# A change to a kernel

A Trainium2 kernel in raw Bass for eight cores. Each change is traced through the code before it is run; then its result is given, and at the end why.

## The inputs

From the reference program:

~~~python
D_MODEL = 1024
BATCH = 32
SEQ = 256
DEPTH = 2
DEC_BATCH = 4
DEC_SEQ = 1024
PAST_LEN = 512
GRID_W = 64
QUERY_BLOCK = 128
ROPE_THETA = 10000.0
EPS = 1e-6
DIFF_HEADS = 4
DIFF_QK = 32
DIFF_V = 64
GQA_HEADS = 4
GQA_KV_HEADS = 2
GQA_HEAD_DIM = 64
SSM_WIDTH = 256
SSM_GROUP = 16
SSM_GROUPS = SSM_WIDTH // SSM_GROUP
SSM_STATE = 64
MLA_HEADS = 4
MLA_Q_RANK = 192
MLA_KV_RANK = 128
MLA_NOPE = 64
MLA_ROPE = 32
MLA_V = 64
MIX_WIDTH = DIFF_HEADS * DIFF_V + GQA_HEADS * GQA_HEAD_DIM + SSM_WIDTH + MLA_HEADS * MLA_V
IN_SIZES = (DIFF_HEADS * 2 * DIFF_QK, DIFF_HEADS * 2 * DIFF_QK, DIFF_HEADS * DIFF_V,
            GQA_HEADS * GQA_HEAD_DIM, GQA_KV_HEADS * GQA_HEAD_DIM, GQA_KV_HEADS * GQA_HEAD_DIM,
            SSM_WIDTH, MLA_Q_RANK, MLA_KV_RANK, MLA_ROPE)
IN_COLS = sum(IN_SIZES)
D_FF = 4 * D_MODEL
N_MOD = 6
F32 = jnp.float32
def setup_inputs(seed: int = 0) -> dict:
    key = jax.random.key(seed)
    ks = iter(jax.random.split(key, 64))
    L, G, P, C = DEPTH, SSM_GROUPS, SSM_STATE, SSM_GROUP
    def nrm(shape, scale=1.0):
        return jax.random.normal(next(ks), shape, F32) * scale
    def gain(shape):
        return 1.0 + nrm(shape, 0.02)
    return {
        'x_prompt': nrm((BATCH, SEQ, D_MODEL)),
        'x_sample': nrm((DEC_BATCH, DEC_SEQ, D_MODEL)),
        'cache_diff_k': nrm((DEC_BATCH, L, PAST_LEN, DIFF_HEADS, 2 * DIFF_QK)),
        'cache_diff_v': nrm((DEC_BATCH, L, PAST_LEN, DIFF_HEADS, DIFF_V)),
        'cache_gqa_k': nrm((DEC_BATCH, L, PAST_LEN, GQA_KV_HEADS, GQA_HEAD_DIM)),
        'cache_gqa_v': nrm((DEC_BATCH, L, PAST_LEN, GQA_KV_HEADS, GQA_HEAD_DIM)),
        'cache_mla_ckv': nrm((DEC_BATCH, L, PAST_LEN, MLA_KV_RANK)),
        'cache_mla_krope': nrm((DEC_BATCH, L, PAST_LEN, MLA_ROPE)),
        'state_ssm_re': nrm((DEC_BATCH, L, 2, G, P), 0.3),
        'state_ssm_im': nrm((DEC_BATCH, L, 2, G, P), 0.3),
        'c': nrm((DEC_BATCH, D_MODEL)),
        'c_ctx': nrm((D_MODEL,)),
        'norm1_g': gain((L, D_MODEL)),
        'norm2_g': gain((L, D_MODEL)),
        'w_ada': nrm((L, D_MODEL, N_MOD * D_MODEL), 0.5 * D_MODEL ** -0.5),
        'b_ada': nrm((L, N_MOD * D_MODEL), 0.02),
        'w_in': nrm((L, D_MODEL, IN_COLS), D_MODEL ** -0.5),
        'w_out': nrm((L, MIX_WIDTH, D_MODEL), MIX_WIDTH ** -0.5),
        'diff_lq1': nrm((L, DIFF_QK), 0.1),
        'diff_lk1': nrm((L, DIFF_QK), 0.1),
        'diff_lq2': nrm((L, DIFF_QK), 0.1),
        'diff_lk2': nrm((L, DIFF_QK), 0.1),
        'diff_subln_g': gain((L, DIFF_V)),
        'gqa_qn_g': gain((L, GQA_HEAD_DIM)),
        'gqa_kn_g': gain((L, GQA_HEAD_DIM)),
        'ssm_a_re': -0.5 + nrm((L, 2, G, P), 0.01),
        'ssm_a_im': math.pi * jnp.arange(P, dtype=F32) + nrm((L, 2, G, P), 0.01),
        'ssm_log_dt': jax.random.uniform(next(ks), (L, 2, G), F32, math.log(1e-3), math.log(1e-1)),
        'ssm_b_re': nrm((L, 2, G, P, C), (2 * C) ** -0.5),
        'ssm_b_im': nrm((L, 2, G, P, C), (2 * C) ** -0.5),
        'ssm_c_re': nrm((L, 2, G, C, P), (2 * P) ** -0.5),
        'ssm_c_im': nrm((L, 2, G, C, P), (2 * P) ** -0.5),
        'ssm_d': nrm((L, SSM_WIDTH)),
        'ssm_w_glu': nrm((L, SSM_WIDTH, 2 * SSM_WIDTH), SSM_WIDTH ** -0.5),
        'mla_qn_g': gain((L, MLA_Q_RANK)),
        'mla_kvn_g': gain((L, MLA_KV_RANK)),
        'mla_w_uq': nrm((L, MLA_Q_RANK, MLA_HEADS * (MLA_NOPE + MLA_ROPE)), MLA_Q_RANK ** -0.5),
        'mla_w_ukv': nrm((L, MLA_KV_RANK, MLA_HEADS * (MLA_NOPE + MLA_V)), MLA_KV_RANK ** -0.5),
        'mlp_w1': nrm((L, D_MODEL, D_FF), D_MODEL ** -0.5),
        'mlp_w2': nrm((L, D_FF, D_MODEL), D_FF ** -0.5),
        'final_norm_g': gain((D_MODEL,)),
    }
~~~

## The kernel

This version passes the check below. Parts that the changes do not touch are left out, as marked.

~~~python
import math
import numpy as np
import concourse.bass as bass
import concourse.mybir as mybir
from concourse.bass_utils import run_bass_kernel_spmd
F32 = mybir.dt.float32
BF16 = mybir.dt.bfloat16
AF = mybir.ActivationFunctionType
ALU = mybir.AluOpType
AX = mybir.AxisListType
MUL, ADD, SUB, MAX, MIN = ALU.mult, ALU.add, ALU.subtract, ALU.max, ALU.min
D = 1024
EPS = 1e-6
TWO_PI = 2.0 * math.pi
MAGIC = 12582912.0
TURN = 6.283185
LAM_INIT = [0.8 - 0.6 * math.exp(-0.3 * l) for l in range(2)]
SC_D, SC_G, SC_M = 32 ** -0.5, 64 ** -0.5, 96 ** -0.5
GELU_A = 2.0 * math.sqrt(2.0 / math.pi)
SET_EXP = "natural_log_exp_and_others"
SET_SIN = "trig_and_small"
C_N1, C_N2, C_ADA, C_KVN, C_QN, C_GK, C_GQ, C_SUB, C_ALL = 0, 8, 16, 64, 65, 67, 68, 69, 70
TILES = ("dk0", "dk1", "gk", "ckv", "cq6", "cq7", "gq0", "gq1", "dq0", "dq1")
RING = 4
class Count:
    def __init__(self, nc, name, book, step=1):
        self.sem = nc.alloc_semaphore(name)
        self.name = name
        self.step = step
        self.value = 0
        self.at = book.setdefault(name, {})
        self.asked = book.setdefault("asked", {})
    def mark(self, key):
        self.value += self.step
        self.at[key] = self.value
        return self.sem, self.step
    def of(self, key):
        self.asked[(self.name, key)] = 1
        return self.sem, self.at.get(key, 1)
class Seen:
    def __init__(self):
        self.value = {}
    def new(self, *pairs):
        out = []
        for count, key in pairs:
            sem, val = count.of(key)
            if self.value.get(count.name, 0) < val:
                self.value[count.name] = val
                out.append((sem, val))
        return out
NORMS = {("n1", 0): 0, ("n2", 0): 1, ("n1", 1): 2, ("n2", 1): 3, ("fin", 1): 4}
def nrm_no(tag, l, g, c):
    return NORMS[(tag, l)] * 24 + g * 8 + c
# ... lines 54 to 69 left out
    def put(slot, stage, t, g):
        out.append((slot, rank[stage], stage, t, g))
# ... lines 72 to 107 left out
        elif t in ("gk", "gq0", "gq1"):
# ... lines 109 to 129 left out
HEADS = {("diff", p, j): (dict(e=4 * p + j, o=4 * p + 2 + j, ke=2 * p, ko=2 * p + 1, v=p, sc=SC_D), ("d", p, j))
         for p in range(2) for j in range(2)}
HEADS.update({("gqa", i): (dict(e=8 + 2 * i, o=9 + 2 * i, ke=4 + i, ko=4 + i, v=2 + i, sc=SC_G), ("m", 2 + i, 0)) for i in range(2)})
HEADS.update({("mla", i): (dict(e=12 + 2 * i, o=13 + 2 * i, ke=6 + 2 * i, ko=7 + 2 * i, v=4 + i, sc=SC_M), ("m", 6 + i, 0))
              for i in range(2)})
HEAD_ORDER = [("mla", 0), ("mla", 1), ("diff", 0, 0), ("diff", 0, 1), ("diff", 1, 0), ("diff", 1, 1), ("gqa", 0), ("gqa", 1)]
def attention_units():
    out = []
    for n in range(16):
        out.append((n // 8,) + HEADS[HEAD_ORDER[n % 8]])
        if n % 2:
            out.append((2,) + HEADS[HEAD_ORDER[n // 2]])
    return out
UNITS = attention_units()
STEPS = [(u, k) for u, (g, _, _) in enumerate(UNITS) for k in range(12 if g < 2 else 2)]
LAST = {u: i for i, (u, k) in enumerate(STEPS)}
LAST_LATENT = max(i for i, (u, k) in enumerate(STEPS) if UNITS[u][2][1] >= 6)
def pair_of(u):
    g, _, dst = UNITS[u]
    first = u if dst[2] == 0 else max(v for v in range(u) if UNITS[v][0] == g and UNITS[v][2] == ("d", dst[1], 0))
    same = [v for v in range(first) if UNITS[v][2][0] == "d" and UNITS[v][2][2] == 1 and (UNITS[v][0] == 2) == (g == 2)]
    before = [v for v in range(u) if UNITS[v][2][0] == "d" and UNITS[v][2][2] == 1]
    return first, (same[-1] if same else None), (before[-1] if before else None)
def attention_work(ada):
    work = {}
    def put(name, engine, length, after, rank):
        work[name] = (engine, length, after, rank)
    for u, (g, _, dst) in enumerate(UNITS):
        pre = [("pv", LAST[u])]
        if u >= 2:
            pre += [("un", u - 2)] + ([("dif", u - 2)] if UNITS[u - 2][2][0] == "d" and UNITS[u - 2][2][2] == 1 else [])
        put(("ce", u), "dve", 1.4, pre, 0)
        put(("co", u), "dve", 1.4, [("ce", u)], 0)
        put(("ral", u), "act", 0.66, [("co", u)], 1)
        put(("rae", u), "act", 0.64, [("ral", u)], 1)
        end = [("rae", u)]
        if dst[0] == "m":
            put(("un", u), "pool", 1.45, end, 1)
            continue
        first, same, before = pair_of(u)
        if dst[2] == 0:
            put(("un", u), "pool", 1.45, end + ([("dout", same)] if same is not None else []), 1)
            continue
        put(("un", u), "pool", 1.45, end + [("un", first)], 1)
        put(("dif", u), "dve", 0.75, [("un", u)], 2)
        put(("dsq", u), "dve", 0.69, [("dif", u)] + ([("dsum", before)] if before is not None else []), 2)
        put(("dsum", u), "pe", 0.25, [("dsq", u)] + ([("dout", before)] if before is not None else []), 1)
        put(("drl", u), "act", 0.7, [("dsum", u)], 0)
        put(("dre", u), "act", 0.64, [("drl", u)], 0)
        put(("dout", u), "dve", 0.75, [("dre", u)], 2)
    for gp in range(8):
        old = [("HP", gp - 1, 0), ("HP", gp - 1, 1), ("yg", gp - 1), ("scan", gp - 1, 1), ("y", gp - 1, 1)] if gp else []
        put(("dec", gp), "dve", 0.65, old[3:4], 2)
        for d in range(2):
            put(("S", gp, d), "pe", 0.55, [("prm", gp)] + old[d:d + 1], 1)
            put(("T", gp, d), "dve", 1.3, [("S", gp, d)], 0)
            put(("W", gp, d), "pool", 1.05, [("T", gp, d)], 0)
# ... lines 187 to 218 left out
GAP = 0.2
FREES = dict(S="T", y="ys", dsum="drl", z2="z2c", z1="zout", ada="adac")
def attention_orders(ada):
# ... lines 222 to 227 left out
    main = [("score", 0), ("score", 1)]
    for i in range(len(STEPS)):
        main += ([("score", i + 2)] if i + 2 < len(STEPS) else []) + [("pv", i)]
    exps = [("exp", i) for i in range(len(STEPS))]
    aside = {"pe": True, "act": True}
    bank = None
    def end_of(x):
        if x in ended:
            return ended[x]
        if x[0] == "prm":
            return max(end_of(("y", x[1] - 2, 1)), end_of(("HT", x[1] - 2, 1)), end_of(("yg", x[1] - 3)) if x[1] > 2 else 0.0) + 8.0
        if x[0] == "ygT":
            return end_of(("yg", 7)) + 23.0
        if x[0] == "tile":
            return end_of(("adai", x[1])) + 6.0
        return never
    def start_of(x):
# ... lines 245 to 248 left out
        elif x[0] == "pv":
            u, k = STEPS[x[1]]
            after = [("exp", x[1])]
            if k == 0 and u:
                after += [("ce", u - 1)] + ([("co", u - 2)] if u > 1 else [])
        else:
            after = work[x][2]
        return max([end_of(y) + GAP for y in after], default=0.0)
    def bank_free(x, now):
        if bank is None or x == ("y", bank[1], 1):
            return True
        return end_of(bank) + GAP <= now
# ... lines 261 to 292 left out
BUILD = ["ld", "dt", "adt", "arg", "mag", "red", "sin", "pow", "cf", "gin"]
# ... lines 294 to 296 left out
def build_program():
    book = {}
    _emit(book)
    nc = _emit(book)
    for name, key in book["asked"]:
        assert key in book[name], (name, key)
    return nc
def _emit(book):
    nc = bass.Bass("TRN2", target_bir_lowering=False, dynamic_dma_scratch_size=4096)
    pe, act, dve, pool, sp = nc.tensor, nc.scalar, nc.vector, nc.gpsimd, nc.sync
    sPE, sACT, sDVE, sPOOL, sSP = Seen(), Seen(), Seen(), Seen(), Seen()
    def din(name, shape):
        return nc.dram_tensor(name, list(shape), F32, kind="ExternalInput").ap()
    def dout(name, shape):
        return nc.dram_tensor(name, list(shape), F32, kind="ExternalOutput").ap()
# ... lines 312 to 352 left out
    xpark = nc.dram_tensor("xpark", [128, 3, 8, 512], F32).ap()
    u_dr = nc.dram_tensor("u_dr", [2, 2, 128, 8, 192], BF16).ap()
    y_dr = nc.dram_tensor("y_dr", [2, 2, 128, 8, 192], BF16).ap()
    prm_dr = nc.dram_tensor("prm_dr", [2, 8, 128, 2048], BF16).ap()
    tab_dr = nc.dram_tensor("tab_dr", [2, 8, 128, 2, 2, 192], F32).ap()
    def sb(name, shape, dt):
        return nc.alloc_sbuf_tensor(name, list(shape), dt)
# ... lines 360 to 362 left out
    Hr = sb("Hr", [128, 8 * 1536], BF16)
    Xr = sb("Xr", [128, 3 * 8 * 512], F32)
    Ur = sb("Ur", [128, 2 * 1536], BF16)
    Nr = sb("Nr", [128, 2048], F32)
# ... lines 367 to 386 left out
    Ht = Hr[:, :].rearrange("p (c n) -> p c n", c=8)
    Xt = Xr[:, :].rearrange("p (g c n) -> p g c n", g=3, c=8)
    def f32v(t, off, n):
        return t[:, off // 4: off // 4 + n]
    def bfx(off, n):
        return Xr[:, off // 4: off // 4 + n // 2].bitcast(BF16)
    sqn = [Nr[:, i * 256:(i + 1) * 256].bitcast(BF16) for i in range(2)]
    tn = [Nr[:, 512 + i * 512: 1024 + i * 512] for i in range(2)]
# ... lines 395 to 406 left out
    wo = [Kr[:, 12288 + i * 1024: 12288 + (i + 1) * 1024].rearrange("p (c n) -> p c n", c=8) for i in range(8)]
    rope = Xr[:, 0:4096].rearrange("p (r n) -> p r n", r=4)
    ring = [bfx(16384 + i * 2048, 1024).rearrange("p (c n) -> p c n", c=8) for i in range(RING)]
    sqi = [bfx(24576 + i * 1024, 512) for i in range(3)]
    ri = [f32v(Xr, 27648 + i * 2048, 512) for i in range(2)]
    ckvp = bfx(31744, 512)
    ti = [[bfx(32768 + i * 2048 + k * 1024, 512) for k in range(2)] for i in range(2)]
    zi = [f32v(Xr, 36864 + i * 2048, 512) for i in range(2)]
    raw = [f32v(Xr, 40960 + i * 2048, 512) for i in range(2)]
    cqn = [bfx(45056 + i * 1024, 512) for i in range(2)]
    ckvn = [bfx(47104 + i * 1024, 512) for i in range(2)]
    prm = [bfx(i * 7168, 2048) for i in range(2)]
    tab = [f32v(Xr, i * 7168 + 4096, 768).rearrange("p (d r n) -> p d r n", d=2, r=2) for i in range(2)]
    Ug = bfx(16384, 3072).rearrange("p (g n) -> p g n", g=16)
    ygT = bfx(16384, 3072).rearrange("p (i s k) -> p i s k", i=2, s=8)
    yraw = f32v(Xr, 47104, 384).rearrange("p (r n) -> p r n", r=2)
    yt = sb("yt_sb", [128, 2, 192], F32)[:, :, :]
    wk = [[f32v(Xr, 22528 + d * 4608 + i * 1536, 384).rearrange("p (r n) -> p r n", r=2) for i in range(3)]
          for d in range(2)]
    glu_t = [f32v(Xr, 22528 + i * 2048, 512) for i in range(2)]
    HP = [bfx(14336 + d * 768, 384).rearrange("p (r n) -> p r n", r=2) for d in range(2)]
    pT = [bfx(32768 + i * 2048, 1024) for i in range(3)]
    Db = [f32v(Xr, 38912, 512), Ur[:, 2048:3072].bitcast(F32)]
    Ob = [f32v(Xr, 40960, 512), f32v(Xr, 45056, 512)]
    O1[0] = f32v(Xr, 43008, 512)
    dsq = Nr[:, 1792:2048].bitcast(BF16)
    aT = Kr[:, 0:12288].rearrange("p (j n) -> p j n", j=8)
    wbuf = [Vr[:, i * 4096:(i + 1) * 4096] for i in range(4)]
    rl = [Vr[:, 16384 + i * 512: 16384 + (i + 1) * 512] for i in range(4)]
    def qf(off, n):
        return Qr[:, off // 2: off // 2 + 2 * n].bitcast(F32)
    def qb(off, n):
        return Qr[:, off // 2: off // 2 + n]
    b_sa = qf(0, 48).rearrange("p (r q) -> p r q", r=3)
    b_B = qf(192, 512).rearrange("p (r q c) -> p r q c", r=2, q=16)
    b_C = qf(2240, 512).rearrange("p (r q c) -> p r q c", r=2, q=16)
    b_e = qf(4288, 384).rearrange("p (a q s) -> p a q s", a=3, q=16)
    b_mag = qf(5824, 384)
    b_k = qf(7360, 129)
    b_pw = qf(7876, 768).rearrange("p (r a q s) -> p r a q s", r=2, a=3, q=16)
    b_Bb = qf(10948, 512).rearrange("p (r q c) -> p r q c", r=2, q=16)
    b_cf = qf(12996, 256).rearrange("p (n q) -> p n q", n=16)
    b_id = qf(14020, 128)
    b_tri = qf(14532, 256).rearrange("p (d n) -> p d n", d=2)
    b_sd = qf(15556, 16)
    NT = 384 + 2064
    b_trig = [Kr[:, 0:4 * NT].bitcast(F32).rearrange("p (r n) -> p r n", r=2), qf(15620, 2 * NT).rearrange("p (r n) -> p r n", r=2)]
    b_tab = [t[:, :, 384:NT].rearrange("p r (q k) -> p r q k", q=16) for t in b_trig]
    def quad(off):
        return qf(off, 512).rearrange("p (q s c) -> p q s c", q=4, s=8)
# ... lines 457 to 465 left out
    PP = [nc.alloc_psum_tensor(f"pp{b}", [128, 1024], F32) for b in range(4)]
    def bank(b):
        return PP[b // 2][:, (b % 2) * 512:(b % 2) * 512 + 512]
    hold = {b: [] for b in range(8)}
    def C(name, step=1):
        return Count(nc, name, book, step)
    pe_ada, pe_nrm, pe_in, pe_sec, pe_sc, pe_pv_c, pe_ax = [C("pe_" + n) for n in
                                                          ("ada", "nrm", "in", "sec", "sc", "pv", "ax")]
    pe_op, pe_w1, pe_w2, pe_sb = [C("pe_" + n) for n in ("op", "w1", "w2", "sb")]
    a_set, a_sq, a_r, a_h, a_in, a_ex, a_un, a_ax, a_rl, a_sb = [C("a_" + n) for n in
                                                                 ("set", "sq", "r", "h", "in", "ex", "un", "ax", "rl", "sb")]
    v_set, v_ada, v_t, v_h, v_in, v_un, v_ax, v_op, v_w1, v_w2, v_sb = [
        C("v_" + n) for n in ("set", "ada", "t", "h", "in", "un", "ax", "op", "w1", "w2", "sb")]
    g_set, g_vone, g_un, g_ax, g_sb = [C("g_" + n) for n in ("set", "vone", "un", "ax", "sb")]
# ... lines 480 to 493 left out
    def x_ready(tag, l, g, c):
        if tag == "n1" and l == 0:
            return (d_x[g], ("in", 0))
        if tag == "n2":
            return (v_op, (l, g, c))
        return (v_w2, (l - 1 if tag == "n1" else l, 3, g, c))
    def sq_buf(tag, l, c):
        return sq0[c] if (tag, l) == ("n1", 0) else sqn[c % 2]
    def r_buf(tag, l, g):
        return Nr[:, 0:512] if (tag, l, g) == ("n1", 0, 1) else rn
    def act_sq(tag, l, g, c):
        n = nrm_no(tag, l, g, c)
        first = (tag, l) == ("n1", 0)
        for w in sACT.new(x_ready(tag, l, g, c)):
            act.wait_ge(*w)
        if not first or g:
            for w in sACT.new((pe_nrm, n - 8 if first else n - 2)):
                act.wait_ge(*w)
        if tag == "n2" and g == 0 and c == 0:
            for w in sACT.new((d_fin, l)):
                act.wait_ge(*w)
        act.activation(out=sq_buf(tag, l, c), in_=Xt[:, g, c, :], func=AF.Square).then_inc(*a_sq.mark(n))
    def pe_sum(tag, l, g, c):
        n = nrm_no(tag, l, g, c)
        for w in sPE.new((a_sq, n), *(hold[7] if c == 0 else [])):
            pe.wait_ge(*w)
        pe.matmul(bank(7), lhsT=ones, rhs=sq_buf(tag, l, c), start=(c == 0), stop=(c == 7)).then_inc(*pe_nrm.mark(n))
        hold[7] = [(a_r, ("ln", n - c))]
# ... lines 522 to 536 left out
    BEFORE = {}
    def on_act(tag, l):
        return (tag, l) == ("n1", 0)
    def h_done(tag, l, g, c=7):
        return (a_h if on_act(tag, l) else v_h, nrm_no(tag, l, g, c))
# ... lines 542 to 547 left out
        def scaled(c):
            dve.scalar_tensor_tensor(out=tn[c % 2], in0=Xt[:, g, c, :], scalar=mod[:, l, j0 + 8 + c, cd:cd + 1],
                                     in1=r_buf(tag, l, g), op0=MUL, op1=MUL).then_inc(*v_t.mark(n0 + c))
        def shifted(c):
            for w in sDVE.new((v_t, n0 + c)):
                dve.wait_ge(*w)
            dve.tensor_scalar(Ht[:, c, g * 512:(g + 1) * 512], tn[c % 2], mod[:, l, j0 + c, cd:cd + 1], None,
                              op0=ADD).then_inc(*v_h.mark(n0 + c))
# ... lines 556 to 576 left out
    def act_h(tag, l, g):
        n0 = nrm_no(tag, l, g, 0)
        cd = 0 if g < 2 else 1
        j0 = 0 if tag == "n1" else 24
        for c in range(8):
            for w in sACT.new((v_t, n0 + c)):
                act.wait_ge(*w)
            act.activation(out=Ht[:, c, g * 512:(g + 1) * 512], in_=tn[c % 2], func=AF.Identity,
                           bias=mod[:, l, j0 + c, cd:cd + 1]).then_inc(*a_h.mark(n0 + c))
    def dve_fin(g):
        n0 = nrm_no("fin", 1, g, 0)
        for w in sDVE.new((a_r, ("r", n0))):
            dve.wait_ge(*w)
        for c in range(8):
            dve.scalar_tensor_tensor(out=Xt[:, g, c, :], in0=Xt[:, g, c, :], scalar=gfin[:, c:c + 1], in1=rn,
                                     op0=MUL, op1=MUL).then_inc(*v_t.mark(n0 + c))
    ADA = [[(0, n) for n in range(16, 48)] + [(1, n) for n in range(16)], [(1, n) for n in range(16, 48)]]
    def pe_ada_tile(w_tile, ps, first):
        for kc in range(8):
            ins = pe.matmul(ps, lhsT=w_tile(kc), rhs=csT[:, kc, :], start=(first and kc == 0), stop=(kc == 7),
                            skip_group_check=True)
        return ins
    def dve_scale(l, which):
        j = 8 if which == 0 else 32
        g0 = C_N1 if which == 0 else C_N2
        dve.scalar_tensor_tensor(out=mod[:, l, j:j + 8, :], in0=mod[:, l, j:j + 8, :], scalar=1.0,
                                 in1=cols[:, l, g0:g0 + 8].unsqueeze(2).to_broadcast([128, 8, 2]), op0=ADD,
                                 op1=MUL).then_inc(*v_ada.mark(("s", l, which)))
    def pw(r, a, j):
        return b_pw[:, r, a, 4 * j:4 * j + 4, :].unsqueeze(3).to_broadcast([128, 4, 8, 16])
    def bc(t, r, j):
        return t[:, r, 4 * j:4 * j + 4, :].unsqueeze(2).to_broadcast([128, 4, 8, 16])
    def sp_build(l, st):
        if st == "ld":
# ... lines 611 to 613 left out
            sp.dma_start(out=b_sa, in_=sa_d[l]).then_inc(*d_sa.mark((l, 0)))
            sp.dma_start(out=b_e.rearrange("p a q s -> p (a q s)"), in_=expo_d.to_broadcast([128, 384])).then_inc(*d_sa.mark((l, 1)))
            sp.dma_start(out=b_k, in_=kidx_d.to_broadcast([128, 129])).then_inc(*d_sa.mark((l, 2)))
            sp.dma_start(out=b_B, in_=sb_d[l]).then_inc(*d_bld.mark((l, 0)))
            sp.dma_start(out=b_C, in_=sc_d[l]).then_inc(*d_bld.mark((l, 1)))
# ... lines 619 to 663 left out
    def dve_build(l, st):
        for _ in dve_pieces(l, st):
            pass
    def dve_pieces(l, st):
        def chain(ins, key):
            ins.then_inc(*v_sb.mark((l, key)))
            return (v_sb, (l, key))
        def tt(key, out, a, b, op):
            return chain(dve.tensor_tensor(out=out, in0=a, in1=b, op=op), key)
# ... lines 673 to 863 left out
        def done(ins, key):
            key = (l, key) if isinstance(key, str) else (l,) + key
            ins.then_inc(*g_sb.mark(key))
            for w in sPOOL.new((g_sb, key)):
                pool.wait_ge(*w)
# ... lines 869 to 879 left out
            def half(t, g):
                return t[64 * g:64 * g + 64].rearrange("p q s c -> p q (s c)")
# ... lines 882 to 900 left out
    ORDER = inproj_order()
    EVS = ("EVKR", "EVN20", "EVN31", "EVR", "EVK20", "EVK31", "EVV01", "EVV23", "EV")
    QUERIES = ("cq", "gq0", "gq1", "dq0", "dq1")
    ON_DVE = ("EVR", "EVKR", "EVV01", "EVV23")
    def ev_on_dve(stage, t):
        return stage in ON_DVE or (stage == "EV" and t == "dq1")
    SECS = ("ONES", "COMB", "KCOMB", "UQR", "UQ20", "UQ31", "UCOMB", "UK20", "UK31", "UV01", "UV23")
    BANK = {}
# ... lines 909 to 911 left out
        elif s[0] in SECS:
            BANK[s] = 4 + sum(k[0] in SECS for k in BANK) % 4
    SQNO = {}
# ... lines 915 to 918 left out
    RNO, TNO, ZNO, WNO = {}, {}, {}, {}
# ... lines 920 to 928 left out
    SQAT = {v: k for k, v in SQNO.items()}
    RAT, TAT, ZAT, WAT = [{v: k for k, v in t.items()} for t in (RNO, TNO, ZNO, WNO)]
    LASTSEC = [s for s in ORDER if s[0] in SECS][-1]
    LASTM = [s for s in ORDER if s[0] == "M"][-1]
    LASTV = [s for s in ORDER if s[0] in ("N", "CAST", "T", "T0", "UT") or ev_on_dve(s[0], s[1])][-1]
    LASTA = [s for s in ORDER if s[0] in ("SQ", "RAW", "R") or (s[0] in EVS and not ev_on_dve(s[0], s[1]) and not (s[1] == "gk" and s[2] == 2))][-1]
    def VOUT(l):
        return [(d_vst[k], (l, 8 + k)) for k in range(4)]
    def kcols(g):
        return slice(0, 512) if g == 3 else slice(512 + g * 512, 1024 + g * 512)
    def src_bank(stage, t, g):
        if t == "cq":
            return BANK[({"EVR": "UCOMB" if g < 2 else "UQR", "UT": "UQR", "EVN20": "UQ20", "EVN31": "UQ31"}[stage], t, g)]
        if t == "kr":
            return BANK[("M", "cq7", g)] if stage in ("T0", "RAW") else BANK[("KCOMB", t, g)]
        if t == "ckv":
            return BANK[("U" + stage[2:], t, g)]
        if stage in ("T0", "RAW"):
            return BANK[("M", t, g)]
        return BANK[("COMB" if g < 2 else "M", t, g)]
# ... lines 949 to 976 left out
    def ev_from(l, stage, t, g):
        if t == "cq":
            return (pe_sec, (l, {"EVR": "UCOMB" if g < 2 else "UQR", "EVN20": "UQ20", "EVN31": "UQ31"}[stage], t, g))
        if t == "kr":
            return (pe_sec, (l, "KCOMB", t, g))
        if t == "ckv":
            return (pe_sec, (l, "U" + stage[2:], t, g))
        if t == "gk" and g == 2:
            return (v_in, (l, "N", t, g))
        return (pe_sec, (l, "COMB", t, g)) if g < 2 else (pe_in, (l, "M", t, g))
    def ev_key(l, stage, t, g):
        return (v_in if ev_on_dve(stage, t) else a_in, (l, stage, t, g))
# ... lines 989 to 1008 left out
    def act_early(l, g, parts="uv"):
# ... lines 1010 to 1014 left out
        for k in range(4 if "v" in parts else 0):
# ... lines 1016 to 1022 left out
            act.copy(V5[:, kt, 2:4, 0:3:2, :], ps[:, 256:384].rearrange("p (r d) -> p r d", r=2).unsqueeze(2)
                     .to_broadcast([128, 2, 2, 64])).then_inc(*a_in.mark((l, "v", k, g)))
    def sp_early(l, g):
        for k in range(4):
            for w in sSP.new((a_in, (l, "vs", k, g))):
                sp.wait_ge(*w)
            sp.dma_start(out=ndgv_d[l, 4 * g + k], in_=vst[k]).then_inc(*d_vst[k].mark((l, 4 * g + k)))
    def m_done(l, t, g):
        if t == "cq6":
            return [(v_in, (l, "N", "cq", g))]
        if t == "cq7":
            return [(v_in, (l, "N", "cq", g)), (a_in, (l, "RAW", "kr", g)), (v_in, (l, "T0", "kr", g))]
        if t in ("ckv", "gk", "gq0", "gq1"):
            return [(v_in, (l, "N", t, g))]
        out = [(a_in, (l, "RAW", t, g))] if t[0:2] == "dk" else []
        return out + ([(v_in, (l, "T0", t, g))] if g < 2 else [ev_key(l, "EV", t, g)])
    def sec_done(l, st, t, g):
        if st == "ONES":
            return [(a_in, (l, "LN", t, g))]
        if st == "UQR" and g < 2:
            return [(v_in, (l, "UT", t, g))]
        ev = {"COMB": "EV", "KCOMB": "EVKR", "UQR": "EVR", "UCOMB": "EVR", "UQ20": "EVN20", "UQ31": "EVN31"}.get(st) or "EV" + st[1:]
        return [ev_key(l, ev, t, g)]
# ... lines 1046 to 1232 left out
        def tile(n):
            if n >= RING:
                for w in sPOOL.new((pe_in, (l, "M", TILES[n - RING], 2))):
                    pool.wait_ge(*w)
            pool.dma_start(out=ring[n % RING], in_=win_d[l, 2 + n]).then_inc(*d_ring[n % RING].mark((l, n)))
# ... lines 1238 to 1271 left out
    def obank(u, i):
        return 4 + (2 * u + i) % 3
    def keys_of(u, k):
        g = UNITS[u][0]
        if g < 2:
            return [(slice(k * 128, k * 128 + 128), k, slice(0, 512))]
        return [(slice(1536 + 256 * k + 128 * i, 1536 + 256 * k + 128 * i + 128), 12 + 2 * k + i, slice(256 * k, 256 * k + 256))
                for i in range(2)]
    def pe_score(l, i):
        u, k = STEPS[i]
        g, h, _ = UNITS[u]
        b0 = 2 * (i % 2)
        for w in sPE.new(*hold[b0]):
# ... lines 1285 to 1295 left out
    def pe_pv(l, i):
        u, k = STEPS[i]
        g, h, _ = UNITS[u]
        for w in sPE.new((a_ex, (l, i))):
            pe.wait_ge(*w)
# ... lines 1301 to 1314 left out
        if k == nk - 1:
            for e in range(2):
                hold[obank(u, e)] = [(v_un, (l, u, e))]
    def act_exp(l, i):
        u, k = STEPS[i]
        for w in sACT.new((pe_sc, (l, i)), *([(pe_pv_c, (l, i - 3))] if i >= 3 else [])):
            act.wait_ge(*w)
        act.activation(out=pT[i % 3], in_=PP[i % 2][:, :], func=AF.Exp, scale=UNITS[u][1]["sc"]).then_inc(*a_ex.mark((l, i)))
    def one_col():
        return epsc[:, 1:2]
    def act_aux(l, op):
        def link(key, out, src, func, waits, **kw):
            for w in sACT.new(*waits):
                act.wait_ge(*w)
            act.activation(out=out, in_=src, func=func, **kw).then_inc(*a_ax.mark((l,) + key))
        name, u = op[0], op[1]
        if name == "ral":
            link(op, Db[u % 2], Db[u % 2], AF.Ln, [(v_un, (l, u, 1))])
        elif name == "rae":
            link(op, Db[u % 2], Db[u % 2], AF.Exp, [(a_ax, (l, "ral", u))], scale=-1.0)
        elif name == "drl":
            before = pair_of(u)[2]
            link(op, R2, bank(7), AF.Ln, [(pe_ax, (l, "dsum", u))] + ([(v_un, (l, "dout", before))] if before is not None else []),
                 scale=1.0 / 64, bias=epsc[:, 0:1])
        elif name == "dre":
            link(op, R2, R2, AF.Exp, [(a_ax, (l, "drl", u))], scale=-0.5)
        elif name == "ye":
            link(op, yt, yt, AF.Exp, [(g_ax, (l, "yk", u))], scale=-1.0)
        elif name == "yl":
            link(op, yt, yt, AF.Ln, [(a_ax, (l, "ye", u))], bias=one_col())
        elif name == "yx":
            link(op, yt, yt, AF.Exp, [(a_ax, (l, "yl", u))], scale=-1.0)
        else:
            t = glu_t[op[1]]
            if name == "ze":
                link(op, t, t, AF.Exp, [(v_ax, (l, "z2c") + op[1:])], scale=-1.0)
            elif name == "zl":
                link(op, t, t, AF.Ln, [(a_ax, (l, "ze") + op[1:])], bias=one_col())
            elif name == "zx":
                link(op, t, t, AF.Exp, [(a_ax, (l, "zl") + op[1:])], scale=-1.0)
    def pe_aux(l, op):
        for w in sPE.new(*hold[7]):
            pe.wait_ge(*w)
        o = bank(7)
        if op[0] == "dsum":
            for w in sPE.new((v_un, (l, "dsq", op[1]))):
                pe.wait_ge(*w)
            ins = pe.matmul(o, lhsT=blk64, rhs=dsq, start=True, stop=True)
            hold[7] = [(a_ax, (l, "drl", op[1]))]
        elif op[0] == "S":
            _, gp, d = op
# ... lines 1366 to 1386 left out
        elif op[0] in ("z2", "z1"):
# ... lines 1388 to 1399 left out
            ins = pe_ada_tile(lambda kc: adab[n % 2][:, kc, :], o[:, 0:2], True)
            ins.then_inc(*pe_ada.mark(ADA[l][n]))
            hold[7] = [(v_ada, ADA[l][n])]
            return
        ins.then_inc(*pe_ax.mark((l,) + op))
    def unit_out(u):
        g, _, dst = UNITS[u]
        if dst[0] == "m":
            return Ht[:, dst[1], g * 512:(g + 1) * 512]
        return O1[g // 2] if dst[2] == 0 else Ob[u % 2]
    def dve_aux(l, op):
        def tt(out, a, b, o_):
            return dve.tensor_tensor(out=out, in0=a, in1=b, op=o_)
        if op[0] in ("ce", "co"):
            u = op[1]
            i = 0 if op[0] == "ce" else 1
            for w in sDVE.new((pe_pv_c, (l, LAST[u])), *([(g_un, (l, u - 2))] if u >= 2 else []),
                              *([(v_un, (l, "dif", u - 2))] if u >= 2 and UNITS[u - 2][2][0] == "d" and UNITS[u - 2][2][2] else [])):
                dve.wait_ge(*w)
            b = bank(obank(u, i))
            here, there = slice(64 * i, 64 * i + 64), slice(64 - 64 * i, 128 - 64 * i)
            dve.tensor_copy(Db[u % 2][here, :], b[there, :])
            dve.tensor_copy(Ob[u % 2][here, :], b[here, :]).then_inc(*v_un.mark((l, u, i)))
        elif op[0] == "dif":
            u = op[1]
            for w in sDVE.new((g_un, (l, u)), (g_un, (l, pair_of(u)[0]))):
                dve.wait_ge(*w)
            o1 = O1[UNITS[u][0] // 2]
            dve.scalar_tensor_tensor(out=o1, in0=Ob[u % 2], scalar=lam[:, l:l + 1], in1=o1, op0=MUL, op1=ADD).then_inc(
                *v_un.mark((l, "dif", u)))
        elif op[0] == "dsq":
            u = op[1]
            before = pair_of(u)[2]
            for w in sDVE.new((v_un, (l, "dif", u)), *([(pe_ax, (l, "dsum", before))] if before is not None else [])):
                dve.wait_ge(*w)
            o1 = O1[UNITS[u][0] // 2]
            tt(dsq, o1, o1, MUL).then_inc(*v_un.mark((l, "dsq", u)))
        elif op[0] == "dout":
            u = op[1]
            g, _, dst = UNITS[u]
            for w in sDVE.new((a_ax, (l, "dre", u))):
                dve.wait_ge(*w)
            dve.scalar_tensor_tensor(out=Ht[:, dst[1], g * 512:(g + 1) * 512], in0=O1[g // 2], scalar=cols[:, l, C_SUB:C_SUB + 1],
                                     in1=R2, op0=MUL, op1=MUL).then_inc(*v_un.mark((l, "dout", u)))
        elif op[0] == "dec":
            gp = op[1]
# ... lines 1446 to 1450 left out
        elif op[0] == "T":
# ... lines 1452 to 1454 left out
            S = bank(7)[:, 0:384].rearrange("p (r n) -> p r n", r=2)
            cs, sn = tab[gp % 2][:, d, 0, :], tab[gp % 2][:, d, 1, :]
            tt(wk[d][0], S, cs.unsqueeze(1).to_broadcast([128, 2, 192]), MUL)
            tt(wk[d][1][:, 0, :], S[:, 1, :], sn, MUL)
            dve.scalar_tensor_tensor(out=wk[d][1][:, 1, :], in0=S[:, 0, :], scalar=-1.0, in1=sn, op0=MUL, op1=MUL).then_inc(
# ... lines 1460 to 1472 left out
        elif op[0] == "HT":
# ... lines 1474 to 1476 left out
            G = wk[d][0]
            cs, sn = tab[gp % 2][:, d, 0, :], tab[gp % 2][:, d, 1, :]
            tt(wk[d][1], G, cs.unsqueeze(1).to_broadcast([128, 2, 192]), MUL)
            tt(wk[d][2][:, 0, :], G[:, 1, :], sn, MUL)
            dve.scalar_tensor_tensor(out=wk[d][2][:, 1, :], in0=G[:, 0, :], scalar=-1.0, in1=sn, op0=MUL, op1=MUL).then_inc(
# ... lines 1482 to 1492 left out
        elif op[0] == "zout":
            _, f, g = op
            for w in sDVE.new((pe_ax, (l, "z1", f, g)), (a_ax, (l, "zx", f, g))):
                dve.wait_ge(*w)
            tt(Ht[:, 4 + f, g * 512:(g + 1) * 512], bank(7), glu_t[f], MUL).then_inc(*v_ax.mark((l, "zout", f, g)))
        elif op[0] == "adac":
            tl, n = ADA[l][op[1]]
            for w in sDVE.new((pe_ada, (tl, n))):
                dve.wait_ge(*w)
            dve.tensor_scalar(mod[:, tl, n, :], bank(7)[:, 0:2], cols[:, tl, C_ADA + n:C_ADA + n + 1], None, op0=ADD).then_inc(
                *v_ada.mark((tl, n)))
    def pool_ada_tile(l, n):
        tl, t = ADA[l][n]
        for w in sPOOL.new((pe_ada, ADA[l][n - 2]) if n >= 2 else (d_ud, (l, 1))):
            pool.wait_ge(*w)
        pool.dma_start(out=adab[n % 2], in_=wada_d[tl, t]).then_inc(*d_ada[n % 2].mark((l, n)))
    def pool_aux(l, op):
        if op[0] == "un":
            u = op[1]
            g, _, dst = UNITS[u]
            same = pair_of(u)[1] if dst[0] == "d" and dst[2] == 0 else None
            for w in sPOOL.new((a_ax, (l, "rae", u)),
                               *([(v_un, (l, "dout", same))] if same is not None else [])):
                pool.wait_ge(*w)
            pool.tensor_tensor(out=unit_out(u), in0=Ob[u % 2], in1=Db[u % 2], op=MUL).then_inc(*g_un.mark((l, u)))
        elif op[0] == "W":
            _, gp, d = op
            for w in sPOOL.new((v_ax, (l, "T", gp, d))):
                pool.wait_ge(*w)
            pool.tensor_tensor(out=wk[d][2], in0=wk[d][0], in1=wk[d][1], op=ADD if d == 0 else SUB).then_inc(
                *g_ax.mark((l, "W", gp, d)))
        elif op[0] == "HP":
            _, gp, d = op
            q = 2 * gp + d
            for w in sPOOL.new((v_ax, (l, "HT", gp, d)), *([(pe_ax, (l, "y", gp - 1, 1))] if gp else [])):
                pool.wait_ge(*w)
            a, b = wk[d][1], wk[d][2]
            o = HP[d]
            if d == 0:
                pool.tensor_tensor(out=fin[:, q], in0=a[:, :, 31:192:32], in1=b[:, :, 31:192:32], op=SUB)
                pool.tensor_tensor(out=o[:, :, 1:192], in0=a[:, :, 0:191], in1=b[:, :, 0:191], op=SUB).then_inc(
                    *g_ax.mark((l, "HP0", gp, d)))
                zc, mc, hc = slice(128, 192, 32), slice(32, 128, 32), 0
            else:
                pool.tensor_tensor(out=fin[:, q], in0=a[:, :, 0:192:32], in1=b[:, :, 0:192:32], op=ADD)
                pool.tensor_tensor(out=o[:, :, 0:191], in0=a[:, :, 1:192], in1=b[:, :, 1:192], op=ADD).then_inc(
                    *g_ax.mark((l, "HP0", gp, d)))
                zc, mc, hc = slice(159, 192, 32), slice(31, 127, 32), 127
            for w in sPOOL.new((g_ax, (l, "HP0", gp, d))):
                pool.wait_ge(*w)
            pool.memset(o[:, :, zc], 0.0)
            pool.tensor_scalar(o[:, :, mc], o[:, :, mc], role[:, 0:1], None, op0=MUL)
            pool.tensor_copy(o[:, :, hc], h0b[:, q, :]).then_inc(*g_ax.mark((l, "HP", gp, d)))
        elif op[0] == "ysq":
            gp = op[1]
            for w in sPOOL.new((v_ax, (l, "ys", gp)), *([(g_ax, (l, "yg", gp - 1))] if gp else [])):
                pool.wait_ge(*w)
            pool.tensor_tensor(out=yt, in0=yraw, in1=yraw, op=MUL).then_inc(*g_ax.mark((l, "ysq", gp)))
        elif op[0] == "yw":
            gp = op[1]
            for w in sPOOL.new((g_ax, (l, "ysq", gp))):
                pool.wait_ge(*w)
            pool.tensor_scalar(yt, yt, GELU_A * 0.044715, GELU_A, op0=MUL, op1=ADD).then_inc(*g_ax.mark((l, "yw", gp)))
        elif op[0] == "yz":
            gp = op[1]
            for w in sPOOL.new((g_ax, (l, "yw", gp))):
                pool.wait_ge(*w)
            pool.tensor_tensor(out=yt, in0=yt, in1=yraw, op=MUL).then_inc(*g_ax.mark((l, "yz", gp)))
        elif op[0] == "yk":
            gp = op[1]
            for w in sPOOL.new((g_ax, (l, "yz", gp))):
                pool.wait_ge(*w)
            pool.tensor_scalar(yt, yt, -42.0, None, op0=MAX).then_inc(*g_ax.mark((l, "yk", gp)))
        elif op[0] == "yg":
            gp = op[1]
            for w in sPOOL.new((a_ax, (l, "yx", gp))):
                pool.wait_ge(*w)
            pool.tensor_tensor(out=Ug[:, 2 * gp:2 * gp + 2, :], in0=yraw, in1=yt, op=MUL).then_inc(*g_ax.mark((l, "yg", gp)))
        elif op[0] == "adai":
            pool_ada_tile(l, op[1])
        elif op[0] == "wo":
            f = op[1]
            for w in sPOOL.new((pe_sc, (l, LAST_LATENT))):
                pool.wait_ge(*w)
            pool.dma_start(out=wo[f], in_=wout_d[l, f]).then_inc(*d_wo[f].mark(l))
    def sp_attention(l):
# ... lines 1579 to 1582 left out
        for w in sSP.new(h_done("n1", l, 2)):
            sp.wait_ge(*w)
        sp.dma_start(out=dmask, in_=dmask_d.to_broadcast([128, 192])).then_inc(*d_dm.mark(l))
        sp_inproj(l)
        for w in sSP.new((d_ud, (l, 1)), (pe_in, (l,) + LASTM), (pe_sec, (l,) + LASTSEC), (v_in, (l,) + LASTV), (a_in, (l,) + LASTA)):
            sp.wait_ge(*w)
        def params(gp):
            sp.dma_start(out=prm[gp % 2], in_=prm_dr[l, gp]).then_inc(*d_prm[gp % 2].mark((l, gp, 0)))
            sp.dma_start(out=tab[gp % 2].rearrange("p d r n -> p (d r n)"), in_=tab_dr[l, gp].rearrange("p d r n -> p (d r n)")).then_inc(
                *d_prm[gp % 2].mark((l, gp, 1)))
# ... lines 1593 to 1619 left out
        for g in range(3):
# ... lines 1621 to 1626 left out
            else:
                for w in sSP.new((pe_pv_c, (l, len(STEPS) - 1)), (g_un, (l, len(UNITS) - 2)), (g_un, (l, len(UNITS) - 1)),
                                 *[(v_un, (l, "dout", u)) for u in DIFF_ENDS]):
                    sp.wait_ge(*w)
            src = xT_d if l == 0 else xpark
            sp.dma_start(out=Xt[:, g, :, :], in_=src[:, g, :, :]).then_inc(*d_x[g].mark(("re", l)))
    DIFF_ENDS = [u for u, x in enumerate(UNITS) if x[2][0] == "d" and x[2][2] == 1]
    pcount = [0]
    def next_bank():
        pcount[0] += 1
        return pcount[0] % 7
    PBANK = {}
    def pe_oproj(l, g):
        for w in sPE.new(*[(g_un, (l, u)) for u, x in enumerate(UNITS) if x[0] == g and x[2][0] == "m"],
                         *[(v_un, (l, "dout", u)) for u in DIFF_ENDS if UNITS[u][0] == g], (v_ax, (l, "zout", 0, g)),
                         (v_ax, (l, "zout", 1, g))):
            pe.wait_ge(*w)
# ... lines 1644 to 1651 left out
    def dve_oproj(l, g):
        cd = 0 if g < 2 else 1
        for f in range(8):
            for w in sDVE.new((pe_op, (l, g, f)), (d_x[g], ("re", l))):
                dve.wait_ge(*w)
            dve.scalar_tensor_tensor(out=Xt[:, g, f, :], in0=bank(PBANK["op", l, g, f]), scalar=mod[:, l, 16 + f, cd:cd + 1],
                                     in1=Xt[:, g, f, :], op0=MUL, op1=ADD).then_inc(*v_op.mark((l, g, f)))
    W1V = [w.rearrange("p (c n) -> p c n", c=8) for w in wbuf]
    W2V = [w.rearrange("p (j n) -> p j n", j=4) for w in wbuf]
    def pe_w1_tile(l, q, g, j):
        n = 4 * q + j // 4
        b = PBANK["w1", l, q, g, j] = next_bank()
        for w in sPE.new(h_done("n2", l, g), (d_wb[n % 4], (l, n)), *hold[b]):
            pe.wait_ge(*w)
        m0 = (j % 4) * 128
        for c in range(8):
            ins = pe.matmul(bank(b), lhsT=W1V[n % 4][:, c, m0:m0 + 128], rhs=Ht[:, c, g * 512:(g + 1) * 512], start=(c == 0),
                            stop=(c == 7))
        ins.then_inc(*pe_w1.mark((l, q, g, j)))
        hold[b] = [(a_rl, (l, q, g, j))]
    def act_w1_tile(l, q, g, j):
        n = q * 24 + g * 8 + j
        before = (q, g, j - 4) if j >= 4 else (q, g - 1, j + 4) if g else (q - 1, 2, j + 4)
        for w in sACT.new((pe_w1, (l, q, g, j)), *([(v_w1, (l,) + before)] if n >= 4 else [])):
            act.wait_ge(*w)
        act.activation(out=rl[n % 4], in_=bank(PBANK["w1", l, q, g, j]), func=AF.Relu).then_inc(*a_rl.mark((l, q, g, j)))
    def dve_w1_tile(l, q, g, j):
        n = q * 24 + g * 8 + j
        for w in sDVE.new((a_rl, (l, q, g, j))):
            dve.wait_ge(*w)
        dve.tensor_tensor(out=aT[:, j, g * 512:(g + 1) * 512], in0=rl[n % 4], in1=rl[n % 4], op=MUL).then_inc(
            *v_w1.mark((l, q, g, j)))
    def pe_w2_tile(l, q, g, f):
        b = PBANK["w2", l, q, g, f] = next_bank()
        for w in sPE.new((v_w1, (l, q, g, 7)), (d_wb[2], (l, 4 * q + 2)), (d_wb[3], (l, 4 * q + 3)), *hold[b]):
            pe.wait_ge(*w)
        for j in range(8):
            ins = pe.matmul(bank(b), lhsT=W2V[2 + j // 4][:, j % 4, f * 128:(f + 1) * 128], rhs=aT[:, j, g * 512:(g + 1) * 512],
                            start=(j == 0), stop=(j == 7))
        ins.then_inc(*pe_w2.mark((l, q, g, f)))
        hold[b] = [(v_w2, (l, q, g, f))]
    def dve_w2_tile(l, q, g, f):
        cd = 0 if g < 2 else 1
        for w in sDVE.new((pe_w2, (l, q, g, f))):
            dve.wait_ge(*w)
        dve.scalar_tensor_tensor(out=Xt[:, g, f, :], in0=bank(PBANK["w2", l, q, g, f]), scalar=mod[:, l, 40 + f, cd:cd + 1],
                                 in1=Xt[:, g, f, :], op0=MUL, op1=ADD).then_inc(*v_w2.mark((l, q, g, f)))
    BUILD_AT = {"dt": 6, "adt": 8, "arg": 9, "mag": 16, "red": 16, "sin": 29, "pow": 36, "cf": 38, "gin": 46, "zero": 146}
# ... lines 1700 to 1703 left out
    def build_steps(l, slot):
        return [st for st in BUILD if l == 0 and BUILD_AT.get(st) == slot]
    def pool_chunk(l, n):
        q, r = n // 4, n % 4
        if q:
            for w in sPOOL.new((pe_w1, (l, q - 1, 2, 3 + 4 * r)) if r < 2 else (pe_w2, (l, q - 1, 2, 7))):
                pool.wait_ge(*w)
        if r < 2:
            pool.dma_start(out=W1V[r], in_=w1_d[l, 2 * q + r]).then_inc(*d_wb[r].mark((l, n)))
        else:
            pool.dma_start(out=W2V[r], in_=w2_d[l, 2 * q + r - 2]).then_inc(*d_wb[r].mark((l, n)))
    def pool_small(l):
        pool_wu(l)
        pool.dma_start(out=wuq[:, :, :], in_=wuq_d[l]).then_inc(*d_small.mark((l, 0)))
        pool.dma_start(out=wukv[:, :], in_=wukv_d[l]).then_inc(*d_small.mark((l, 1)))
        pool.dma_start(out=wglu[:, :, :], in_=wglu_d[l]).then_inc(*d_small.mark((l, 2)))
    def pool_wu(l):
        for i in range(2):
            pool.dma_start(out=wu[i], in_=win_d[l, i]).then_inc(*d_wu.mark((l, i)))
        pool.dma_start(out=wv, in_=wv_d[l]).then_inc(*d_wu.mark((l, 2)))
    ORDERS = [attention_orders(len(ADA[l])) for l in range(2)]
    ADA0 = [wbuf[c].rearrange("p (n c m) -> p n c m", n=4, c=8) for c in range(4)]
    SETUP = BUILD[1:BUILD.index("gin") + 1]
    def batch(j, *names):
        return [st for st in BUILD if isinstance(st, tuple) and st[1] == j and st[0] in names]
# ... lines 1729 to 1731 left out
        def built(j):
            for st in batch(j, "tr", "mm"):
                pe_build(0, st)
# ... lines 1735 to 1820 left out
        def built(j):
            for st in batch(j, "tr"):
                act_build(0, st)
# ... lines 1824 to 1883 left out
    def vector_program():
        begun = []
        def dve_piece(l, slot):
            begun.extend(dve_pieces(1, st) for st in build_steps(l, slot - 1))
            while begun:
                if next(begun[0], "end") != "end":
                    return
                begun.pop(0)
# ... lines 1892 to 1901 left out
        def built(j, *names):
            for st in batch(j, *names):
                dve_build(0, st)
# ... lines 1905 to 1928 left out
        for c in range(4):
            for w in sDVE.new((pe_ada, ("c", c))):
                dve.wait_ge(*w)
            dve.tensor_tensor(out=mod[:, 0, 4 * c:4 * c + 4, :], in0=bank(c)[:, 0:8].rearrange("p (n k) -> p n k", k=2),
                              in1=cols[:, 0, C_ADA + 4 * c:C_ADA + 4 * c + 4].unsqueeze(2).to_broadcast([128, 4, 2]), op=ADD).then_inc(
                *v_ada.mark(("c", c)))
        for w in sDVE.new((v_ada, ("c", 3))):
# ... lines 1936 to 2026 left out
    def sync_program():
# ... lines 2028 to 2032 left out
        sp.dma_start(out=role[:, :], in_=role_d).then_inc(*d_cst.mark(3))
        sp.dma_start(out=Nr[:, 64:320], in_=lamv_d.to_broadcast([128, 256])).then_inc(*d_cst.mark(4))
        for g in range(3):
            for w in sSP.new(*([(d_ada[3], ("c", 3))] if g == 1 else [(d_wu, (0, 2))] if g == 2 else [])):
# ... lines 2037 to 2068 left out
    ZOUT = [n for n in range(len(ZNO)) if ZAT[n][0] in ("ckv", "gk")]
# ... lines 2070 to 2075 left out
def _split_in(w):
    idx = np.cumsum([256, 256, 256, 256, 128, 128, 256, 192, 128, 32])[:-1]
    return dict(zip(("dq", "dk", "dv", "gq", "gk", "gv", "u", "cq", "ckv", "kr"), np.split(w, idx, axis=-1)))
def _rows(w):
    return w.reshape(-1, 128, w.shape[-1]).transpose(1, 0, 2)
# ... lines 2081 to 2122 left out
def make_in_maps(inputs):
# ... lines 2124 to 2155 left out
    def pair(x):
        y = x.reshape((2, 2, 8, 2, 64) + x.shape[4:])
        y = np.moveaxis(y, (3, 4, 2, 1), (1, 2, 3, 4))
        return y.reshape((2, 128, 16) + x.shape[4:])
# ... lines 2160 to 2164 left out
    sh["sd"] = np.tile(a["ssm_d"].reshape(2, 16, 16).transpose(0, 2, 1), (1, 8, 1))
# ... lines 2166 to 2168 left out
    def feat(x):
        return np.ascontiguousarray(x.reshape(3, 512, 8, 128).transpose(3, 0, 2, 1))
# ... lines 2171 to 2209 left out
    def tokens(y):
        return np.asarray(y).transpose(1, 3, 2, 0).reshape(1536, -1)
    y_sample = np.stack([tokens(results[2 * b]["yT"])[0:1024] for b in range(4)])
    def prompts(per_core):
        out = []
        for b in range(4):
            out.append(per_core(results[2 * b])[1024:])
            out.append(per_core(results[2 * b + 1]))
        y = np.concatenate(out, 0)
        return y.reshape(32, 256, -1)
# ... lines 2220 to 2236 left out
_CACHE = {}
def kernel(**inputs):
    if "nc" not in _CACHE:
        _CACHE["nc"] = build_program()
    res = run_bass_kernel_spmd(_CACHE["nc"], make_in_maps(inputs), core_ids=list(range(8)))
    return assemble(res.results)
~~~

## The check

Each version is built for the chip and then run in the instruction-level simulator with its race detector on. The run must end, and the outputs must be finite and agree with the reference within bounds. A version can fail by a data race, a semaphore race, a deadlock, NaN or inf, wrong values, a read of memory that it has not written, or a refusal by the build. The simulator fills memory that was never written with NaN and refuses most reads of bytes that still belong to an earlier tile.

## Change 1, to the kernel above

~~~diff
--- before.py
+++ after.py
@@ -150,6 +150,7 @@
     same = [v for v in range(first) if UNITS[v][2][0] == "d" and UNITS[v][2][2] == 1 and (UNITS[v][0] == 2) == (g == 2)]
     before = [v for v in range(u) if UNITS[v][2][0] == "d" and UNITS[v][2][2] == 1]
     return first, (same[-1] if same else None), (before[-1] if before else None)
+ON_ACT = (len(UNITS) - 2, len(UNITS) - 1)
 def attention_work(ada):
     work = {}
     def put(name, engine, length, after, rank):
@@ -160,9 +161,14 @@
             pre += [("un", u - 2)] + ([("dif", u - 2)] if UNITS[u - 2][2][0] == "d" and UNITS[u - 2][2][2] == 1 else [])
         put(("ce", u), "dve", 1.4, pre, 0)
         put(("co", u), "dve", 1.4, [("ce", u)], 0)
-        put(("ral", u), "act", 0.66, [("co", u)], 1)
-        put(("rae", u), "act", 0.64, [("ral", u)], 1)
-        end = [("rae", u)]
+        if u in ON_ACT:
+            put(("ral", u), "act", 0.66, [("co", u)], 1)
+            put(("rae", u), "act", 0.64, [("ral", u)], 1)
+            end = [("rae", u)]
+        else:
+            put(("rr", u), "dve", 0.45, [("co", u)], 1)
+            put(("rt", u), "dve", 0.7, [("rr", u)], 1)
+            end = [("rt", u)]
         if dst[0] == "m":
             put(("un", u), "pool", 1.45, end, 1)
             continue
@@ -429,6 +435,7 @@
     Db = [f32v(Xr, 38912, 512), Ur[:, 2048:3072].bitcast(F32)]
     Ob = [f32v(Xr, 40960, 512), f32v(Xr, 45056, 512)]
     O1[0] = f32v(Xr, 43008, 512)
+    r16 = [f32v(Xr, 48640 + 64 * i, 16) for i in range(2)]
     dsq = Nr[:, 1792:2048].bitcast(BF16)
     aT = Kr[:, 0:12288].rearrange("p (j n) -> p j n", j=8)
     wbuf = [Vr[:, i * 4096:(i + 1) * 4096] for i in range(4)]
@@ -1418,8 +1425,23 @@
                 dve.wait_ge(*w)
             b = bank(obank(u, i))
             here, there = slice(64 * i, 64 * i + 64), slice(64 - 64 * i, 128 - 64 * i)
-            dve.tensor_copy(Db[u % 2][here, :], b[there, :])
+            if u in ON_ACT:
+                dve.tensor_copy(Db[u % 2][here, :], b[there, :])
+            else:
+                dve.transpose(out=Db[u % 2][there, :], in_=b[there, :])
             dve.tensor_copy(Ob[u % 2][here, :], b[here, :]).then_inc(*v_un.mark((l, u, i)))
+        elif op[0] == "rr":
+            u = op[1]
+            for w in sDVE.new((v_un, (l, u, 1)), *([(v_un, (l, "rt", u - 2))] if u >= 2 else [])):
+                dve.wait_ge(*w)
+            for i in range(2):
+                here, there = slice(64 * i, 64 * i + 64), slice(64 - 64 * i, 128 - 64 * i)
+                dve.reciprocal(r16[u % 2][here, :], Db[u % 2][there, 0:512:32]).then_inc(*v_un.mark((l, "rr", u, i)))
+        elif op[0] == "rt":
+            u = op[1]
+            for w in sDVE.new((v_un, (l, "rr", u, 1))):
+                dve.wait_ge(*w)
+            dve.transpose(out=Db[u % 2], in_=r16[u % 2].unsqueeze(2).to_broadcast([128, 16, 32])).then_inc(*v_un.mark((l, "rt", u)))
         elif op[0] == "dif":
             u = op[1]
             for w in sDVE.new((g_un, (l, u)), (g_un, (l, pair_of(u)[0]))):
@@ -1511,7 +1533,7 @@
             u = op[1]
             g, _, dst = UNITS[u]
             same = pair_of(u)[1] if dst[0] == "d" and dst[2] == 0 else None
-            for w in sPOOL.new((a_ax, (l, "rae", u)),
+            for w in sPOOL.new((a_ax, (l, "rae", u)) if u in ON_ACT else (v_un, (l, "rt", u)),
                                *([(v_un, (l, "dout", same))] if same is not None else [])):
                 pool.wait_ge(*w)
             pool.tensor_tensor(out=unit_out(u), in0=Ob[u % 2], in1=Db[u % 2], op=MUL).then_inc(*g_un.mark((l, u)))
~~~

### Trace

1. The hunks in order.
 - `ON_ACT` names the last two units, 22 and 23 of 24.
 - `attention_work`: for the other 22 units, ACT ops `ral`/`rae` are replaced by DVE ops `rr`/`rt`, and `un` follows `rt`.
 - `r16`: two fp32 [128,16] views of `Xr` at byte 48640 + 64*i.
 - `ce`/`co`: the PSUM-to-`Db` copy becomes a transpose onto the same partitions; new `rr` and `rt` branches use `v_un`.
 - Pool `un`: its wait changes from `a_ax rae` to `v_un rt`.

2. Unit list. Each of the 16 values of n gives one unit, and odd n adds a second, so there are 24. Unit 22 is ("gqa", 1) of g=1 and unit 23 is ("gqa", 1) of g=2. Both have dst "m", so every "d" unit takes the new path, and `dif` still waits on `g_un`. The old ACT path stays whole for 22 and 23: copy `b[there]` to `Db[here]`, `ral` on `(v_un, (l,u,1))`, `rae`, then `un` on `rae`.

3. Do the numbers come out the same? In the old code `Db[here]` received `b[there]`, and the result was multiplied elementwise into `Ob[here]`, so the 64 rows of `b[there]` each carry the denominator den[n].
 - The Trainium skill, on the Vector engine, describes its transpose as independent 32x32 blocks. So Db[32a+p, 32k+j] = b[32a+j, 32k+p] = den[32k+p].
 - `Db[there, 0:512:32]` picks j=0, giving 16 columns: den[32k+p]. `r16[here]` then holds 1/den[32k+p], k = 0..15.
 - `rt` reads in[p, 32k+j] = r16[p,k]. Its block transpose gives Db[32a+p, 32k+j] = r16[32a+j, k] = 1/den[32k+j]. For column 0 (k=0, j=0) this is 1/den[0], for column 37 (k=1, j=5) 1/den[37], for column 511 (k=15, j=31) 1/den[511]. Every partition of the half receives the right reciprocal.

4. Are the two halves swapped correctly? For i=0, `here` is 0:64 and `there` 64:128. `ce` puts bank `obank(u,0)` rows 64:128 into Db[64:128], and `rr` i=0 reads Db[64:128] into r16[0:64]. For i=1, `co` fills Db[0:64] and `rr` writes r16[64:128]. Ob[0:64] comes from bank e=0 and meets r16[0:64], so head and denominator match, and all 128 rows of `r16` are written before `rt` reads them.

5. Does `r16` overlap anything live? `Xr` holds 49152 bytes per partition. `yraw` is 47104 + 384*4 = 48640, ending exactly where `r16` starts; `r16` ends at 48768. `Ob[1]` ends at 47104. `ckvn[1]` covers 48128..49152 and Xt[:,2,7] covers 47104..49152.
 - `ckvn` feeds in-projection matmuls. The first `rr` follows `co`, which waits for `pe_pv_c` of unit 0. The skill states that matmuls complete in program order, so earlier PE reads are over by then. `yraw` takes over the same `ckvn` storage.
 - The buffers of lines 395 to 406 are not shown, so any alias there cannot be examined.

6. Does the reload of Xt[:,2] hit a live `r16`? The `else` branch waits for `g_un` of units 22 and 23. The last `r16` user is `rt` of unit 21, `un(21)` waits on it, and `ce(23)` waits `g_un` of 21 before `un(23)` can exist. The reload is therefore behind it.

7. Reuse of `r16[u%2]` and `Db[u%2]`. `rr(u)` waits on `rt(u-2)`; that key exists for every u from 2 to 21. In emission order `ce(u)` depends on `un(u-2)`, which depends on `rt(u-2)`, so the wait never points forward. `ce(u)` waits `g_un(u-2)` before overwriting Db, which covers the Pool reader for u = 2, 12 and 23 alike.

8. Same-engine hazards on DVE, where the skill warns that a read after a write needs a semaphore.
 - `rr` reads Db after waiting `(v_un, (l,u,1))`, the increment on the last copy of `co`. The transposes carry no increment of their own; they precede that copy on a queue the skill calls strict FIFO, with a held pipeline flush between ops. The copy in the old path handed Db to ACT by this increment too.
 - `rt` waits `(v_un, (l,"rr",u,1))`, the second reciprocal, and only then overwrites the Db that `rr` read. Both read-after-write on `r16` and write-after-read on Db are covered.

9. PSUM release. `hold[obank(u, e)]` is `(v_un, (l,u,e))`, still marked on the Ob copy after the transpose out of the same bank. PE cannot restart the bank during the transpose's read.

10. Removed waits. Pool no longer sees `a_ax rae`; `yg` still asks for its own `yx`. `un` reads Ob, whose writer precedes `rt`'s increment. ACT loses the wait on `(v_un, (l,u,1))` for 22 units; `drl` waits on `dsum`, which waits on `dsq` from DVE, and later ones also on the earlier `dout`. Nothing printed leaned on the removed pair.

11. Legality. Transpose input fp32 PSUM at partition 0 or 64, 64 x 512, output fp32 SBUF: both dims are multiples of 32. Reciprocal has one SBUF input and shifts by 64 partitions, as the replaced copy did. No instruction has two SBUF tensor inputs, so the quadrant hang rule is not engaged. `rt` reads a step-0 [128,16,32] view into [128,512], element counts both 512; the skill does not say whether the builder wants equal ranks here, which leaves some doubt.

12. Could the orders deadlock? `rr` depends on `co`, `rt` on `rr`, `un` on `rt`, all in `work`, and the emitted waits ask no more than that graph. The scheduler's loop and the DVE dispatch are partly left out; an unseen mention of `rae` cannot be checked.

13. Weighing. Values, halves, lifetimes and waits all hold in the printed code. The riskiest new access is `rt` overwriting Db and reading `r16` just after `rr`; `for w in sDVE.new((v_un, (l, "rr", u, 1)))` closes it. The remaining doubt is the broadcast operand of the transpose. The forecast is a pass.

Verdict before the run: it passes the check (chance of passing: 82 in 100).

### Result

The version passed the check. It also gave the right result on a Trainium2 chip.

## Why change 1 passed

A near version deadlocked:

~~~text
DeadlockException: Deadlock detected!
simulate(): machine quiescent with 5 timeline(s) still parked — deadlock:
  Core 0: DVE waits for an instruction of its own.
  Core 0: DVE is stuck at I-13232 (EventSemaphore, just before kernel.py:1439): v_un (Sem126) is 26 and must be >= 29. DVE I-13233 (Reciprocal, kernel.py:1439) would add 1, but comes 1 instruction after this wait, on the same engine; 237 more instructions would add to it.
[cut]
~~~

From that version to this one:

~~~diff
--- before.py
+++ after.py
@@ -436,5 +436,5 @@
     Ob = [f32v(Xr, 40960, 512), f32v(Xr, 45056, 512)]
     O1[0] = f32v(Xr, 43008, 512)
-    r16 = f32v(Xr, 48640, 16)
+    r16 = [f32v(Xr, 48640 + 64 * i, 16) for i in range(2)]
     dsq = Nr[:, 1792:2048].bitcast(BF16)
     aT = Kr[:, 0:12288].rearrange("p (j n) -> p j n", j=8)
@@ -1433,14 +1433,14 @@
         elif op[0] == "rr":
             u = op[1]
-            for w in sDVE.new((v_un, (l, u, 1)), *([(v_un, (l, "rt", u - 1))] if u else [])):
+            for w in sDVE.new((v_un, (l, u, 1)), *([(v_un, (l, "rt", u - 2))] if u >= 2 else [])):
                 dve.wait_ge(*w)
             for i in range(2):
                 here, there = slice(64 * i, 64 * i + 64), slice(64 - 64 * i, 128 - 64 * i)
-                dve.reciprocal(r16[here, :], Db[u % 2][there, 0:512:32]).then_inc(*v_un.mark((l, "rr", u, i)))
+                dve.reciprocal(r16[u % 2][here, :], Db[u % 2][there, 0:512:32]).then_inc(*v_un.mark((l, "rr", u, i)))
         elif op[0] == "rt":
             u = op[1]
             for w in sDVE.new((v_un, (l, "rr", u, 1))):
                 dve.wait_ge(*w)
-            dve.transpose(out=Db[u % 2], in_=r16.unsqueeze(2).to_broadcast([128, 16, 32])).then_inc(*v_un.mark((l, "rt", u)))
+            dve.transpose(out=Db[u % 2], in_=r16[u % 2].unsqueeze(2).to_broadcast([128, 16, 32])).then_inc(*v_un.mark((l, "rt", u)))
         elif op[0] == "dif":
             u = op[1]
~~~

The weak place is the `rr` wait, because DVE waits on a count that DVE itself must supply. `attention_work` puts `rr` after `("co", u)` only, so nothing there ties `rr(u)` to `rt(u-1)`, and the order may put `rr(u)` first. The printed wait asks for `(v_un, (l, "rt", u - 2))`. That one cannot point forward: `pre` gives `ce(u)` the predecessor `("un", u - 2)`, `un(u-2)` ends on `("rt", u - 2)`, and `co` and `rr` come after `ce`. Two `r16` buffers, chosen by `u % 2`, make u - 2 the right distance.

The near version had one `r16` and waited for `rt(u - 1)`. Its message says that DVE waits for an instruction of its own: `v_un` is 26 and must reach 29, and the Reciprocal just behind the wait would add 1. Likely the two reciprocals would give 27 and 28 and `rt(u-1)` 29, all queued behind the wait; the message does not name the key. The deciding rule, from the message and the code, is that an engine cannot pass a wait whose increments stand behind it in its own queue.

The values hold because two block transposes around the reciprocal return 1/den to every partition.

The trace in hindsight. The forecast was right. Step 7 decided it: `ce(u)` depends on `un(u-2)`, hence on `rt(u-2)`, so the wait "never points forward". That holds for `u` from 2 to 21.

Step 10 is false in "Pool no longer sees `a_ax rae`": the new line keeps `(a_ax, (l, "rae", u)) if u in ON_ACT`, so units 22 and 23 still wait on it; 22 of 24 units lose it. Step 1 leaves out the same exception where it lists the `ce`/`co` and `un` hunks.

Step 3's equal denominator rows rest on the left-out part of `pe_pv`, step 5's statement of what reads `ckvn` on left-out in-projection lines, and step 6's choice of branch for g = 2 on left-out lines of `sp_attention`.

The result settles step 11's doubt about the transpose of the step-0 view, step 12's doubt about an unseen `rae`, and, for these runs, step 5's doubt about unseen aliases; the chip run also gave the right result.

To carry over. When operations are moved onto one engine under a computed order, check that each wait on that engine's own semaphore names a step that the order's dependency list forces earlier; the number of buffers must match that distance.
